# A change to a kernel

A Trainium2 kernel in raw Bass. Each change is traced through the code before it is run; then its result is given, and at the end why.

## The inputs

From the reference program:

~~~python
D_MODEL = 1024
BATCH = 1
SEQ = 1024
DEPTH = 1
GRID_W = 64
CTX_LEN = 256
D_MIX = D_MODEL
GLA_WIDTH = D_MIX // 2
GLA_HEADS = 4
GLA_DV = GLA_WIDTH // GLA_HEADS
GLA_DK = GLA_DV // 2
GLA_QK = GLA_HEADS * GLA_DK
GLA_LOWRANK = 16
GLA_TAU = 16.0
GLA_CHUNK = 64
SC_WIDTH = D_MIX - GLA_WIDTH
D_FF = 2816
EPS = 1e-6
COL_K = 0
COL_V = COL_K + GLA_QK
COL_AF = COL_V + GLA_WIDTH
COL_AB = COL_AF + GLA_LOWRANK
COL_Q = COL_AB + GLA_LOWRANK
COL_OG = COL_Q + GLA_QK
COL_SB = COL_OG + GLA_WIDTH
COL_SC = COL_SB + SC_WIDTH
COL_SX = COL_SC + SC_WIDTH
D_IN = COL_SX + SC_WIDTH
RWKV_HEAD = 64
RWKV_HEADS = 8
RWKV_DIM = RWKV_HEADS * RWKV_HEAD
W_LORA = 64
A_LORA = 64
G_LORA = 128
DECAY_SCALE = math.exp(-0.5)
LNX_EPS = 64e-5
ATT_HEADS = 8
ATT_KV_HEADS = 2
ATT_HEAD = 64
ATT_DIM = ATT_HEADS * ATT_HEAD
KV_DIM = ATT_KV_HEADS * ATT_HEAD
WINDOW = 128
BLOCK = 128
NEG_INF = -1e30
N_EXPERTS = 16
CAPACITY_FACTOR = 2
EXPERT_FF = 1024
NORM_EPS = 1e-6
_drawn_inputs = setup_inputs
def setup_inputs(seed=0):
    out = dict(first_inputs(seed))
    for name, value in second_inputs(seed + 1).items():
        if name != "x":
            out[name + "_2"] = value
    return out
def setup_inputs(seed=0):
    import zlib
    import numpy as np
    out = dict(_drawn_inputs(seed))
    spreads = {}
    factors = {'ctx': 2.711,
     'b_af': 3.37,
     'b_ab': 4.019,
     'g_head': 3.253,
     'b_sc': 8.0,
     'b_cf': 8.0,
     'w_up_f_2': 5.1,
     'w_up_b_2': 5.134,
     'k_k_2': 7.899,
     'k_a_2': 3.494,
     'ln_x_b_2': 8.0,
     'attn_sink_2': 8.0}
    for name, (base, spread) in spreads.items():
        noise = np.random.default_rng([zlib.crc32(name.encode()), seed]).standard_normal(out[name].shape)
        drawn = base * np.exp(spread * noise) if base else spread * noise
        out[name] = jnp.asarray(drawn.astype(out[name].dtype))
    for name, factor in factors.items():
        out[name] = (out[name] * factor).astype(out[name].dtype)
    return out
~~~

## The kernel

This version passes the check below. Parts that the changes do not touch are left out, as marked.

~~~python
from contextlib import ExitStack
import numpy as np
import concourse.bass as bass
import concourse.mybir as mybir
F32 = mybir.dt.float32
F32R = mybir.dt.float32r
U32 = mybir.dt.uint32
ALU = mybir.AluOpType
ACT = mybir.ActivationFunctionType
AX = mybir.AxisListType.X
P = 128
KB = 1024
# ... lines 13 to 15 left out
TT, CTT = T // P, CT // P
# ... lines 17 to 19 left out
LOWR = 16
# ... lines 21 to 26 left out
GRID_W = 64
GRID_H = T // GRID_W
C_K, C_V, C_AF, C_Q = 0, 256, 768, 800
C_OG, C_SB, C_SC, C_SX = 1056, 1568, 2080, 2592
RD, RH, RN = 512, 8, 64
# ... lines 32 to 36 left out
AH, AKV, ADH, WIN = 8, 2, 64, 128
NE, CAP, EF = 16, 128, 1024
NEG = -1e30
LEVELS = 7
M_ID, M_UI, M_US, M_LI, M_LS, M_BO, M_LO = 0, 1, 2, 3, 4, 5, 6
M_UP = M_LO + LEVELS
# ... lines 43 to 46 left out
    low = [(r >> (l + 1) == c >> (l + 1)) & ((r >> l) % 2 == 1) & ((c >> l) % 2 == 0) for l in range(LEVELS)]
# ... lines 48 to 64 left out
        at = 0
# ... lines 66 to 73 left out
    def __init__(self, nc, dram):
        self.nc, self.dram, self.stages = nc, dram, 0
        self.psum = nc.alloc_psum_tensor("psum", [P, 8, 512], F32)
        self.masks = self.at("masks", 0, [P, N_MASKS, P])
        self.pcol = self.at("param_columns", 10.5, [P, 3 * P])
        self.x = self.at("x_stream", 44, [P, TT, D])
    def at(self, name, kb, shape, dtype=F32):
        return self.nc.alloc_sbuf_tensor_at(name, shape, dtype, offset=Core.FIRST + int(kb * KB))
# ... lines 82 to 88 left out
    def mask(self, m):
        return self.masks[:, m, :]
# ... lines 91 to 94 left out
    def __init__(self, core, name):
        self.core, self.nc, self.name = core, core.nc, name
# ... lines 97 to 103 left out
        before = 100 + ((n + 2) % Core.BANKS) * Core.BANK
        if n > 0:
            @opened.gpsimd
            def _(pool):
                pool.sem_clear(range(before, before + Core.BANK))
        self.b = opened
        return self
    def sem(self, name):
        assert len(self.handles) < Core.BANK
        h = self.nc.alloc_semaphore(f"{self.name}_{name}", self.first + len(self.handles))
        self.handles.append(h)
        return h
    def sems(self, *names):
        return [self.sem(n) for n in names]
# ... lines 118 to 129 left out
def high_part(nc, out, src, scale=1.0):
    return nc.scalar.activation(out, src, ACT.Copy, scale=scale)
# ... lines 132 to 139 left out
    nc, dram, ps = core.nc, core.dram, core.psum
# ... lines 141 to 149 left out
    core.ctx = core.at("ctx_tiles", 170, [P, CTT, D])
    core.x0 = core.at("x_tiles", 116, [P, TT, D])
# ... lines 152 to 161 left out
        def _(pool):
            nc.gpsimd.memset(rows[:], 0.0).then_inc(zeroed, 1)
            nc.gpsimd.memset(ones[:], 1.0).then_inc(zeroed, 1)
# ... lines 165 to 262 left out
def stage_norm_turn(core, name, jobs, scratch_kb, store=None, load=()):
    nc, ps = core.nc, core.psum
# ... lines 265 to 272 left out
        rows_in, squares, root_in, rooted, inverse, scaled, normed, turned = s.sems(
            "rows_in", "squares", "root_in", "rooted", "inverse", "scaled", "normed", "turned")
# ... lines 275 to 340 left out
        def _(pool):
            for t, (_, _, shift, _, _) in enumerate(tiles):
                if shift is not None:
                    pool.wait_ge(scaled, t + 1)
                    nc.gpsimd.tensor_tensor(hbuf[:, t % 2], hbuf[:, t % 2], shift, ALU.add).then_inc(normed, 1)
# ... lines 346 to 368 left out
def stage_project_mix(core):
    nc, dram, ps = core.nc, core.dram, core.psum
    w_in = dram["w_in"][0]
    NT = CTT + TT
# ... lines 373 to 378 left out
    low = core.low = core.at("gate_low", 186, [2 * LOWR, NT * P])
# ... lines 380 to 385 left out
        part = core.hT_ctx if t0 < CT else core.hT_x
# ... lines 387 to 539 left out
def stage_gates(core):
    nc, dram, ps = core.nc, core.dram, core.psum
    NT = CTT + TT
# ... lines 543 to 546 left out
    pl = core.pl = core.at("chunk_decay", 10, [P, 4, NT])
# ... lines 548 to 559 left out
        def _(pool):
            nc.gpsimd.memset(wg[:], 0.0).then_inc(zeroed, 1)
            nc.gpsimd.memset(reset[:], 1.0).then_inc(zeroed, 1)
            pool.wait_ge(zeroed, 2)
            nc.gpsimd.memset(reset.ap().rearrange("p (c t) -> p c t", t=CH)[:, :, 0:1], 0.0).then_inc(zeroed, 1)
        @s.b.sync
        def _(sp):
            sp.wait_ge(zeroed, 1)
            sp.dma_start(wg[0:LOWR, 0, :], dram["w_af"][0]).then_inc(w_in, 16)
            sp.dma_start(wg[LOWR:2 * LOWR, 1, :], dram["w_ab"][0]).then_inc(w_in, 16)
# ... lines 570 to 640 left out
    nc, ps = core.nc, core.psum
# ... lines 642 to 644 left out
    kh = core.at("k_hat", 36, [P, 4, P])
    khT = core.at("k_hat_tm", 38, [P, 4, P])
    att = core.at("scores", 40, [P, 2, 4, P])
    vs = core.at("v_chunk", 112, [P, 2, GV])
# ... lines 649 to 652 left out
        zeroed, kh_done, v_staged, qk_staged, turned, khT_done, att_mm, att_done, o_mm, s_mm, s_done, o_out = s.sems(
            "zeroed", "kh_done", "v_staged", "qk_staged", "turned", "khT_done", "att_mm", "att_done", "o_mm", "s_mm",
            "s_done", "o_out")
# ... lines 656 to 678 left out
            def take_turned():
                nc.scalar.activation(khT[:], ps[:, 2, :].rearrange("p (u t) -> p u t", u=4), ACT.Copy
                                     ).then_inc(khT_done, 1)
# ... lines 682 to 748 left out
            def turn():
                for u in U:
                    ins = nc.tensor.transpose(ps[:, 2, u * P:(u + 1) * P], kh[:, u], core.mask(M_ID))
                ins.then_inc(turned, 1)
# ... lines 753 to 802 left out
    nc, ps = core.nc, core.psum
# ... lines 804 to 810 left out
        gain_in, summed, squared, order, rooted, gated, scaled, done, turned, out_done = s.sems(
            "gain_in", "summed", "squared", "order", "rooted", "gated", "scaled", "done", "turned", "out_done")
        @s.b.sync
        def _(sp):
            sp.dma_start(gain[:], dram_row(core.dram["g_head"], DV)).then_inc(gain_in, 16)
        @s.b.gpsimd
        def _(pool):
            pool.wait_ge(gain_in, 16)
            for t in range(TT):
                o = og[:, t].rearrange("p (h n) -> p h n", n=DV)
                nc.gpsimd.tensor_tensor(o, o, gain.ap().unsqueeze(1).to_broadcast([P, NH, DV]), ALU.mult
                                        ).then_inc(gated, 1)
# ... lines 823 to 870 left out
    nc, ps = core.nc, core.psum
# ... lines 872 to 882 left out
        x_in, high, low, used, y_mm, squared, order, rooted, taken, added, stored = s.sems(
            "x_in", "high", "low", "used", "y_mm", "squared", "order", "rooted", "taken", "added", "stored")
# ... lines 885 to 955 left out
            def _(pool):
                pool.wait_ge(x_in, 16)
                for t in range(TT):
                    pool.wait_ge(taken, t + 1)
                    nc.gpsimd.tensor_tensor(x[:, t], x[:, t], y[:], ALU.add).then_inc(added, 1)
# ... lines 961 to 985 left out
def stage_ffn_up(core, hT):
    nc, dram, ps = core.nc, core.dram, core.psum
# ... lines 988 to 996 left out
    with Stage(core, "ffn_up") as s:
        w_in = [s.sem(f"w_in{m}") for m in range(2)]
        high = [s.sem(f"high{m}") for m in range(2)]
        low = [s.sem(f"low{m}") for m in range(2)]
        zeroed, u_mm, g_mm, u_out, order, conv_done, silu_done, ff_done = s.sems(
# ... lines 1002 to 1014 left out
        def _(pe):
            def products(i, before):
# ... lines 1017 to 1029 left out
        def _(pool):
            for j in range(2):
                nc.gpsimd.memset(pad[j][:], 0.0).then_inc(zeroed, 1)
# ... lines 1033 to 1060 left out
        def _(dve):
# ... lines 1062 to 1064 left out
            def conv(i, before, j):
                n, p = i * 2 + (j - 1), 1 - j
                dve.wait_ge(u_out, i * 2 + j)
                for tap in range(9):
                    r, c = divmod(tap, 3)
                    src = pad[p][:, r:r + GRID_H, c:c + GRID_W]
# ... lines 1071 to 1097 left out
    dram = core.dram
    stage_modulation(core)
    rows = core.rows
    core.hT_x = (core.at("mix_x_high", 84, [P, KD, T], F32R), core.at("mix_x_low", 44, [P, KD, T], F32R))
    core.hT_ctx = (core.at("mix_ctx_high", 76, [P, KD, CT], F32R), core.at("mix_ctx_low", 12, [P, KD, CT], F32R))
# ... lines 1103 to 1111 left out
    core.hT2 = (core.at("ffn_high", 132, [P, KD, T], F32R), core.at("ffn_low", 164, [P, KD, T], F32R))
    stage_norm_turn(core, "norm2", [(core.x, TT, rows[:, R_G2], rows[:, R_SH2], core.hT2, 0)], 80)
    stage_ffn_up(core, core.hT2)
    core.x2 = core.at("x_after_ffn", 132, [P, TT, D])
    stage_into_stream(core, "ffn_down", FB, lambda k, g: core.ff[:, k, g * 512:g * 512 + 512],
                      dram["w_down"][0], 164, 180, 12, 196, core.x2, dram["stream"], rows[:, R_GP2], dram["stream"])
def stage_attention_project(core, hT):
    nc, dram, ps = core.nc, core.dram, core.psum
# ... lines 1120 to 1126 left out
    with Stage(core, "att_in") as s:
# ... lines 1128 to 1161 left out
        def _(pool):
            nc.gpsimd.memset(kd[:, :, 0:P], 0.0)
            nc.gpsimd.memset(kd[:, :, P + T:], 0.0)
            nc.gpsimd.memset(v[:, 0], 0.0)
            nc.gpsimd.memset(v[:, TT + 1], 0.0).then_inc(padded, 1)
        @s.b.scalar
        def _(act):
            for n in range(NB):
                act.wait_ge(mm, n + 1)
                dst, scale = (q[:, n], ADH ** -0.5) if n < 4 else (kd[:, n - 4, P:P + T], 1.0)
                nc.scalar.activation(dst, flat[:, 1024 * (n % 4):1024 * (n % 4) + T], ACT.Copy, scale=scale
                                     ).then_inc(out, 1)
        @s.b.vector
        def _(dve):
            for t in range(TT):
                dve.wait_ge(v_mm, t + 1)
                nc.vector.tensor_copy(v[:, t + 1], ps[:, t, 0:P]).then_inc(v_out, 1)
def stage_attention(core):
    nc, dram, ps = core.nc, core.dram, core.psum
# ... lines 1181 to 1190 left out
    with Stage(core, "att") as s:
# ... lines 1192 to 1201 left out
        def _(sp):
            sp.dma_start(bias[:], dram["alibi"]).then_inc(bias_in, 16)
            sp.dma_start(sink[:], dram["attn_sink_2"].to_broadcast([P, AH])).then_inc(sink_in, 16)
# ... lines 1205 to 1278 left out
        def _(dve):
            dve.wait_ge(bias_in, 16)
            dve.wait_ge(sink_in, 16)
            def work(i, before, edge):
# ... lines 1283 to 1307 left out
                for g in range(2):
# ... lines 1309 to 1320 left out
                    nc.vector.tensor_tensor(y[:, 0, 256 * g:256 * g + 256].rearrange("p (h n) -> p h n", h=H),
                                            ps[:, 6, 0:256].rearrange("p (h n) -> p h n", h=H),
                                            stat[:, g, DEN].unsqueeze(2).to_broadcast([P, H, ADH]), ALU.mult
                                            ).then_inc(y_done, 1)
            blocks(dve, work)
def shifted(dst, src, core, block, act, dve, got, half, done, n):
    nc = core.nc
    def on_scalar():
        nc.scalar.activation(dst, src, ACT.Copy, scale=core.keep[:, bass.ds(block, 1)]).then_inc(got, 1)
    def on_vector():
        dve.wait_ge(got, n + 1)
        nc.vector.scalar_tensor_tensor(out=dst[:, 1:T], in0=src[:, 0:T - 1],
                                       scalar=core.pcol[:, bass.ds(block + PCOL["mu_prev_2"], 1)],
                                       in1=dst[:, 1:T], op0=ALU.mult, op1=ALU.add).then_inc(half, 1)
        dve.wait_ge(half, n + 1)
        nc.vector.scalar_tensor_tensor(out=dst[:, 0:T - 1], in0=src[:, 1:T],
# ... lines 1337 to 1342 stand in the diff
    low = core.lows = core.at("rwkv_low", 124, [P, 3, T])
    core.keep = core.at("shift_keep", 10, [P, 16])
    core.one_ka = core.at("one_minus_ka", 10.0625, [P, 4])
    core.yrT = core.at("rwkv_out_cm", 108, [P, 4, T])
    m4 = core.mask4 = core.at("mask_products", 136, [P, 2, 4, P])
    reset = core.reset = core.at("scan_reset", 140, [P, 2, T])
    w = [core.at(f"w_low{n}", 44 + 4 * n, [P, KD, P]) for n in range(3)]
    with Stage(core, "low") as s:
# ... lines 1351 to 1356 stand in the diff
        @s.b.sync
# ... lines 1358 to 1363 stand in the diff
                pe.wait_ge(w_in[n], 16)
                for h in range(2):
                    for k in range(KD):
                        ins = nc.tensor.matmul(ps[:, 2 * n + h, :], w[n][:, k], hT[:, k, 512 * h:512 * h + 512],
                                               start=(k == 0), stop=(k == KD - 1))
                ins.then_inc(mm, 1)
        @s.b.scalar
        def _(act):
            act.wait_ge(keep_done, 1)
            for n in range(3):
                act.wait_ge(mm, n + 1)
                parts[n][0]()
            for n in range(2):
                act.wait_ge(shift, n + 1)
                nc.scalar.activation(low[:, n], low[:, n], funcs[n]).then_inc(act_done, 1)
        @s.b.vector
        def _(dve):
            c = PCOL["mu_prev_2"]
            nc.vector.tensor_tensor(core.keep[:, 0:RB], core.pcol[:, c:c + RB], core.pcol[:, c + RB:c + 2 * RB],
                                    ALU.add).then_inc(keep_half, 1)
# ... lines 1384 to 1395 left out
        def _(pool):
            nc.gpsimd.memset(reset[:], 1.0).then_inc(ones_done, 1)
            pool.wait_ge(ones_done, 1)
            r = reset.ap().rearrange("p d (c t) -> p d c t", t=CH)
            nc.gpsimd.memset(r[:, 0, :, 0:1], 0.0).then_inc(ones_done, 1)
            nc.gpsimd.memset(r[:, 1, :, CH - 1:CH], 0.0).then_inc(ones_done, 1)
def stage_rwkv_prepare(core, hT, pr):
    nc, dram, ps = core.nc, core.dram, core.psum
    flat = ps.ap().rearrange("p b n -> p (b n)")
    bank2 = lambda n: flat[:, 1024 * n:1024 * n + T]
    src = core.src = core.at("chunk_operands", 148, [P, 2, 4, T])
    vc = core.vc = core.at("v_cm", 180, [P, T])
    bonus = core.bonus = core.at("bonus", 184, [P, T])
    pl = core.pl2 = core.at("pair_chunk_decay", 199, [P, 2, TT])
# ... lines 1410 to 1419 left out
    with Stage(core, "prep") as s:
        w_in = [s.sem(f"w_in{n}") for n in range(3)]
        up_in, rkv_mm, w_mm, a_mm, got, half, shift, sg_done, a_done = s.sems(
# ... lines 1423 to 1431 left out
        def _(sp):
            for n in range(3):
                sp.dma_start(w[n][:], weight_columns(dram["w_in_2"][0], pr * P + n * RD, P)).then_inc(w_in[n], 16)
            for m, lower in enumerate(("w_up", "a_up")):
                for d, side in enumerate("fb"):
                    sp.dma_start(up[64 * d:64 * d + 64, m], dram[f"{lower}_{side}_2"][0][:, bass.ds(pr * P, P)]
                                 ).then_inc(up_in, 16)
# ... lines 1439 to 1494 left out
        def _(pool):
            for d in range(2):
                pool.wait_ge(scan_done, d + 1)
                nc.gpsimd.tensor_tensor(src[:, d, 0], b[d][:], sg[d][:], ALU.subtract).then_inc(diff_done, 1)
                pool.wait_ge(kk_done, 1)
                pool.wait_ge(a_done, d + 1)
                nc.gpsimd.tensor_tensor(src[:, d, 3], a[d][:], kk[:], ALU.mult).then_inc(akk_done, 1)
        @s.b.vector
        def _(dve):
# ... lines 1504 to 1517 left out
            for d in range(2):
# ... lines 1519 to 1522 left out
                nc.vector.tensor_tensor(src[:, d, 2], src[:, d, 2], k[:], ALU.mult).then_inc(kd_done, 1)
            dve.wait_ge(kd_done, 2)
            nc.vector.tensor_tensor(t1[:], src[:, 0, 2], src[:, 1, 2], ALU.add).then_inc(sum_kd, 1)
# ... lines 1526 to 1528 left out
            for d in range(2):
                dve.wait_ge(bar_exp, d + 1)
                dve.wait_ge(kk_done, 1)
                nc.vector.tensor_tensor(src[:, d, 0], kk[:], e[:], ALU.mult).then_inc(bar_used, 1)
                dve.wait_ge(p_exp, d + 1)
                end = CH - 1 if d == 0 else 0
                nc.vector.tensor_copy(pl[:, d], src[:, d, 1].rearrange("p (c t) -> p c t", t=CH)[:, :, end]
                                      ).then_inc(pl_done, 1)
                dve.wait_ge(pl_done, d + 1)
                nc.vector.tensor_tensor(src[:, d, 1], src[:, d, 1], r[:], ALU.mult).then_inc(p_used, 1)
                dve.wait_ge(m_exp, d + 1)
                dve.wait_ge(akk_done, d + 1)
                nc.vector.tensor_tensor(src[:, d, 2:4], src[:, d, 2:4], e.ap().unsqueeze(1).to_broadcast([P, 2, T]),
                                        ALU.mult).then_inc(m_used, 1)
# ... lines 1543 to 1607 stand in the diff
                ins = nc.tensor.transpose(ps[:, t // 4, (t % 4) * P:(t % 4 + 1) * P], core.vc[:, t * P:(t + 1) * P],
                                          core.mask(M_ID))
            ins.then_inc(vt_mm, 1)
# ... lines 1611 to 1829 stand in the diff
    G = 2 * TT
    sq = core.at("pair_squares", 44, [P, TT, P])
# ... lines 1832 to 1834 left out
    col = lambda name: core.pcol[:, bass.ds(pr + PCOL[name], 1)]
    by_head = lambda a: a.ap().rearrange("p t (h n) -> p (t h) n", n=RN)
    with Stage(core, "pair_out") as s:
# ... lines 1838 to 1846 stand in the diff
            dve.wait_ge(summed, 1)
            nc.vector.reduce_sum(stat[:, 0], by_head(yf), axis=AX).then_inc(order, 1)
            dve.wait_ge(order, 1)
            nc.vector.tensor_scalar(stat[:, 0], stat[:, 0], 1.0 / RN, None, ALU.mult).then_inc(order, 1)
            dve.wait_ge(order, 2)
            nc.vector.tensor_tensor(by_head(yf), by_head(yf), stat[:, 0].unsqueeze(2).to_broadcast([P, G, RN]),
                                    ALU.subtract).then_inc(centred, 1)
# ... lines 1854 to 1856 left out
            nc.vector.tensor_scalar(stat[:, 1], stat[:, 1], 1.0 / RN, LNX_EPS, ALU.mult, ALU.add).then_inc(order, 1)
# ... lines 1858 to 1863 left out
            nc.vector.tensor_tensor(cm[:], cm[:], core.bonus[:], ALU.add).then_inc(with_bonus, 1)
# ... lines 1865 to 1869 left out
        def _(act):
# ... lines 1871 to 1875 left out
            act.wait_ge(turned, 1)
# ... lines 1877 to 1879 left out
        def _(pe):
# ... lines 1881 to 1886 left out
            for t in range(TT):
                ins = nc.tensor.transpose(ps[:, t // 4, (t % 4) * P:(t % 4 + 1) * P], yf[:, t], core.mask(M_ID))
            ins.then_inc(turned, 1)
def rwkv_pairs(core, hT):
# ... lines 1891 to 1897 stand in the diff
    mt = core.merged = core.at("merged_cm", 124, [P, KD, T])
    hT_split = (core.at("mixers_high", 44, [P, KD, T], F32R), core.at("mixers_low", 76, [P, KD, T], F32R))
# ... lines 1900 to 1903 left out
    core.g_ffn = core.at("gain_ffn", ROW_FFN, [P, D])
    core.g_final = core.at("gain_final", ROW_FINAL, [P, D])
    mixers = (core.yrT, core.yaT)
    with Stage(core, "merge") as s:
        wp_in = [s.sem(f"wp_in{j}") for j in range(2)]
        passed_sp = s.sem("passed_sp")
        wg_in, row_in, h_high, h_low, high, low, g_mm, p_mm, g_out, parts, order = s.sems(
# ... lines 1911 to 2004 left out
def stage_router(core, hT):
    nc, dram, ps = core.nc, core.dram, core.psum
# ... lines 2007 to 2013 left out
    core.vals = core.at("expert_values", 15, [P, NE])
    core.idx = core.at("expert_tokens", 15.25, [P, NE], U32)
    with Stage(core, "router") as s:
        w_in, x_out, mm, order, exp_done, aff_done, turned, affT_done, found, placed, cut, number, back_mm, done = s.sems(
# ... lines 2018 to 2020 left out
        def _(sp):
            sp.dma_start(wr[:], dram["w_router_2"][0].rearrange("(k p) n -> p k n", p=P)).then_inc(w_in, 16)
            sp.dma_start(dram["stream"].rearrange("(t p) d -> p t d", p=P), core.x[:]).then_inc(x_out, 16)
            sp.wait_ge(x_out, 16)
# ... lines 2025 to 2040 left out
        def _(act):
            act.wait_ge(order, 2)
            nc.scalar.activation(aff[:], aff[:], ACT.Exp).then_inc(exp_done, 1)
# ... lines 2044 to 2074 left out
def stage_experts(core):
    nc, dram, ps = core.nc, core.dram, core.psum
# ... lines 2077 to 2081 left out
    hT = core.at("hidden_turned", 64, [P, KD, P])
# ... lines 2083 to 2085 left out
    with Stage(core, "experts") as s:
        w_in = [s.sem(f"w_in{n}") for n in range(6)]
        x_in = [s.sem(f"x_in{j}") for j in range(2)]
        idx_done, x_turned, xT_done, gu_mm, silu_done, hid_done, h_turned, hT_done, w_used, ys_done, y_mm, added = s.sems(
# ... lines 2090 to 2099 left out
        def _(sp):
            def load(i, before, last):
                for j in range(2):
                    for n, name in enumerate(names):
# ... lines 2104 to 2106 left out
                        half = n // 2 if n < 4 else n - 4
                        src = dram[f"exp_w_{name}_2"][0][bass.ds(i * 2 + j, 1)].rearrange(
# ... lines 2109 to 2180 left out
        def _(act):
# ... lines 2182 to 2186 left out
            def work(i, before, last):
                for j in range(2):
# ... lines 2189 to 2196 left out
                    nc.scalar.activation(ys[:, j], ps[:, 6:8, :].rearrange("p b n -> p (b n)"), ACT.Copy,
                                         scale=core.vals[:, bass.ds(i * 2 + j, 1)]).then_inc(ys_done, 1)
# ... lines 2199 to 2217 left out
    nc, dram, x = core.nc, core.dram, core.x
# ... lines 2219 to 2257 left out
def second_block(core):
    dram = core.dram
    hT = core.at("mixers_hT", 76, [P, KD, T])
    core.g_mix = core.at("gain_mix", ROW_MIX, [P, D])
# ... lines 2262 to 2270 left out
    hT = core.at("moe_hT", 76, [P, KD, T])
# ... lines 2272 to 2275 left out
def kernel(**inputs):
# ... lines 2277 to 2284 left out
    dram = {name: nc.dram_tensor(f"in_{name}", a.shape, _mybir.dt.from_np(a.dtype), kind="ExternalInput").ap()
            for name, a in arrays.items()}
    dram["stream"] = nc.dram_tensor("stream", (T, D), F32, kind="Internal").ap()
    dram["hidden"] = nc.dram_tensor("hidden", (T, D), F32, kind="Internal").ap()
    dram["out"] = nc.dram_tensor("out", (1, T, D), F32, kind="ExternalOutput").ap()
    core = Core(nc, dram)
# ... lines 2291 to 2294 left out
~~~

## The check

Each version is built for the chip and then run in the instruction-level simulator with its race detector on. The run must end, and the outputs must be finite and agree with the reference within bounds. A version can fail by a data race, a semaphore race, a deadlock, NaN or inf, wrong values, a read of memory that it has not written, or a refusal by the build. The simulator fills memory that was never written with NaN and refuses most reads of bytes that still belong to an earlier tile. The race detector takes semaphore waits and drains, with what follows from them, as order. Queue order serves between TensorE's matmuls and transposes, except in the row-tile case below; on another engine it does not order a compute instruction's write after an earlier compute instruction's read, whatever the distance. It also counts as data races, when nothing orders them, two engines on one PSUM bank and 32-partition quadrant, reads included; two matmuls from different row tiles of one tiling mode into one bank and quadrant; and two Pool instructions in which different Q7 cores both read or both write the same 16 partitions, the cores being counted from each operand's start partition. A wait on an engine's compute instruction covers its earlier compute instructions. Most reads of SBUF or PSUM bytes last written under another tensor's name are refused, padding included.

## Change 1, to the kernel above

~~~diff
--- before.py
+++ after.py
@@ -1337,6 +1337,8 @@
                                        scalar=core.pcol[:, bass.ds(block + PCOL["mu_next_2"], 1)],
                                        in1=dst[:, 0:T - 1], op0=ALU.mult, op1=ALU.add).then_inc(done, 1)
     return on_scalar, on_vector
+def hT_in_dram(core):
+    return core.dram["hidden"].rearrange("(k p) t -> p k t", p=P)
 def stage_rwkv_low(core, hT):
     nc, dram, ps = core.nc, core.dram, core.psum
     flat = ps.ap().rearrange("p b n -> p (b n)")
@@ -1351,6 +1353,7 @@
         w_in = [s.sem(f"w_in{n}") for n in range(3)]
         keep_half, keep_done, mm, got, half, shift, act_done, const_done, ones_done = s.sems(
             "keep_half", "keep_done", "mm", "got", "half", "shift", "act_done", "const_done", "ones_done")
+        hT_out = s.sem("hT_out")
         funcs = (ACT.Sigmoid, ACT.Tanh, None)
         parts = [shifted(low[:, n], flat[:, 1024 * n:1024 * n + T], core, 12 + n, nc.scalar, nc.vector,
                          got, half, shift, n) for n in range(3)]
@@ -1358,6 +1361,8 @@
         def _(sp):
             for n in range(3):
                 sp.dma_start(w[n][:], weight_columns(dram["w_in_2"][0], (12 + n) * P, P)).then_inc(w_in[n], 16)
+            sp.dma_start(hT_in_dram(core), hT[:]).then_inc(hT_out, 16)
+            sp.wait_ge(hT_out, 16)
         @s.b.tensor
         def _(pe):
             for n in range(3):
@@ -1543,65 +1548,43 @@
                 if d == 0:
                     dve.wait_ge(dots_mm, 1)
                     nc.vector.tensor_tensor(bonus[:], bank2(0), vc[:], ALU.mult).then_inc(bonus_done, 1)
-class Step:
-    def __init__(self, m, base):
-        self.m, self.base, self.half = m, base, base % 2
-    def v(self, per, plus=0):
-        if self.m is None:
-            return self.base * per + plus
-        return self.m * (2 * per) + (self.base * per + plus)
-    def tile(self, d):
-        if d == 0:
-            return self.v(1)
-        return (TT - 1 - self.base) if self.m is None else self.m * -2 + (TT - 1 - self.base)
-    def back(self, n):
-        return None if self.m is None and self.base < n else Step(self.m, self.base - n)
-def chunk_steps(eng, front, both, last):
-    front(Step(None, 0))
-    both(Step(None, 1))
-    with eng.Fori(0, TT // 2 - 1) as m:
-        both(Step(m, 2))
-        both(Step(m, 3))
-    last(Step(None, TT - 1))
 def stage_rwkv_chunks(core):
     nc, ps, src = core.nc, core.psum, core.src
     yd = core.yd = [core.at(f"pair_out{d}", 28 + 4 * d, [P, TT, P]) for d in range(2)]
     vt = core.at("v_pair_tm", 36, [P, TT, P])
-    khT = core.at("hats_turned", 40, [P, 2, 2, 2, P])
-    am = core.at("masked_products", 44, [P, 2, 2, 2, 4, P])
-    xs = core.at("operands_staged", 60, [P, 2, 2, 4, P])
-    tt = core.at("inverse", 68, [P, 2, 2, 4, P])
-    ym = core.at("inverse_step", 190, [P, 2, 2, P])
-    kh = core.at("hats", 192, [P, 2, 2, P])
-    vs = core.at("v_staged", 194, [P, 2, 2, P])
+    am = core.at("masked_products", 40, [P, 4, 2, 2, 4, P])
+    khT = core.at("hats_turned", 72, [P, 4, 2, 2, P])
+    ym = core.at("inverse_step", 80, [P, 2, 2, 2, P])
+    kh = core.at("hats", 84, [P, 2, 2, 2, P])
+    tts = core.at("inverse", 88, [P, 4, 2, 4, P])
     rhs = core.at("u_rhs", 196, [P, 2, 2, RN])
     nu = core.at("minus_u", 197, [P, 2, 2, RN])
     z = core.at("pair_state", 198, [P, 2, RN])
     pl = core.pl2
     MKK, ARK, MKB, ARB = range(4)
     L = LEVELS - 1
+    HEADS, DIRS = range(2), range(2)
+    half_rows = [slice(64 * h, 64 * h + 64) for h in HEADS]
+    def chunk(n, d):
+        return n if d == 0 else TT - 1 - n
+    def operand(n, d, h, kind):
+        c = chunk(n, d)
+        return src[half_rows[h], d, kind, c * P:(c + 1) * P]
+    def tt(n, d):
+        return tts[:, n % 4, d]
+    def chain_bank(n, d):
+        return 4 + 2 * (n % 2) + d
     with Stage(core, "chunks") as s:
-        (vt_mm, vt_out, z_zero, xs_staged, vs_staged, am_mm, am_done, kh_done, kh_mm, khT_done, mkb_mm, t_part,
-         t_done, iy_mm, iy_done, it_mm, rhs_mm, rhs_done, u_mm, u_done, y_mm, y_out, z_mm, z_done) = s.sems(
-            "vt_mm", "vt_out", "z_zero", "xs_staged", "vs_staged", "am_mm", "am_done", "kh_done", "kh_mm",
-            "khT_done", "mkb_mm", "t_part", "t_done", "iy_mm", "iy_done", "it_mm", "rhs_mm", "rhs_done", "u_mm",
-            "u_done", "y_mm", "y_out", "z_mm", "z_done")
-        @s.b.gpsimd
-        def _(pool):
-            def front(n):
-                two = n.back(2)
-                if two is not None:
-                    pool.wait_ge(y_mm, two.v(1, 1))
-                for d in range(2):
-                    ins = nc.gpsimd.tensor_copy(xs[:, n.half, d], src[:, d, :, bass.ds(n.tile(d) * P, P)])
-                ins.then_inc(xs_staged, 1)
-                if two is not None:
-                    pool.wait_ge(z_mm, two.v(1, 1))
-                for d in range(2):
-                    ins = nc.gpsimd.tensor_copy(vs[:, n.half, d:d + 1], vt[:, bass.ds(n.tile(d), 1), :])
-                ins.then_inc(vs_staged, 1)
-            pool.wait_ge(vt_out, 1)
-            chunk_steps(pool, front, front, lambda n: None)
+        (vt_mm, vt_out, z_zero, am_mm, am_done, kh_done, turned, khT_done, t_part, rhs_mm, rhs_done, u_mm, u_done,
+         y_mm, y_out, z_mm, z_done) = s.sems(
+            "vt_mm", "vt_out", "z_zero", "am_mm", "am_done", "kh_done", "turned", "khT_done", "t_part", "rhs_mm",
+            "rhs_done", "u_mm", "u_done", "y_mm", "y_out", "z_mm", "z_done")
+        t_done, iy_mm, iy_done, it_mm = ([s.sem(f"{name}{j}") for j in range(2)]
+                                         for name in ("t_done", "iy_mm", "iy_done", "it_mm"))
+        def t_count(n, l, d):
+            return n // 2 * (2 * L + 2) + 2 * l + d + 1
+        def level_count(n, l, d):
+            return n // 2 * (2 * L) + 2 * (l - 1) + d + 1
         @s.b.tensor
         def _(pe):
             for t in range(TT):
@@ -1611,219 +1594,218 @@
             pe.wait_ge(vt_out, 1)
             pe.wait_ge(z_zero, 1)
             def products(n):
-                one = n.back(1)
-                pe.wait_ge(xs_staged, n.v(1, 1))
-                for d in range(2):
-                    if one is not None or d:
-                        pe.wait_ge(am_done, n.v(2, d))
-                    for h in range(2):
-                        a = slice(64 * h, 64 * h + 64)
-                        right = xs[a, n.half, d, 0:2].rearrange("p k t -> p (k t)")
-                        nc.tensor.matmul(ps[:, h, 0:256], xs[a, n.half, d, 2], right, start=True, stop=True)
-                        ins = nc.tensor.matmul(ps[:, h, 256:512], xs[a, n.half, d, 3], right, start=True, stop=True)
+                for d in DIRS:
+                    if n or d:
+                        pe.wait_ge(am_done, 2 * n + d)
+                    for h in HEADS:
+                        for part, kind in enumerate((2, 3)):
+                            out = ps[:, h, 256 * part:256 * part + 256].rearrange("p (k t) -> p k t", k=2)
+                            ins = nc.tensor.matmul(out, operand(n, d, h, kind), operand(n, d, h, slice(0, 2)),
+                                                   start=True, stop=True)
                     ins.then_inc(am_mm, 1)
-                pe.wait_ge(kh_done, n.v(1, 1))
-                for d in range(2):
-                    if one is not None:
-                        pe.wait_ge(iy_done, n.v(2 * L, d - 1))
+            def turn(n):
+                for d in DIRS:
+                    pe.wait_ge(kh_done, n + 1)
+                    pe.wait_ge(am_done, 2 * n + d + 1)
+                    if n >= 2:
+                        pe.wait_ge(t_done[n % 2], t_count(n - 2, L, d))
+                    b = chain_bank(n, d)
                     for m in range(2):
-                        ins = nc.tensor.transpose(ps[:, 4 + d, 256 + P * m:256 + P * m + P], kh[:, d, m],
-                                                  core.mask(M_ID))
-                    ins.then_inc(kh_mm, 1)
-                for d in range(2):
-                    pe.wait_ge(am_done, n.v(2, d + 1))
-                    if one is not None:
-                        pe.wait_ge(t_done, n.v(2 * L + 2, d - 1))
-                    for h in range(2):
-                        ins = nc.tensor.transpose(ps[:, 6 + d, P * h:P * h + P], am[:, n.half, d, h, MKB],
-                                                  core.mask(M_ID))
-                    ins.then_inc(mkb_mm, 1)
-            def level(n, l):
-                for d in range(2):
-                    pe.wait_ge(t_done, n.v(2 * L + 2, 2 * l + d - 1))
-                    if l == 1:
-                        pe.wait_ge(khT_done, n.v(2, d + 1))
-                    for h in range(2):
-                        ins = nc.tensor.matmul(ps[:, 4 + d, P * h:P * h + P], am[:, n.half, d, h, MKB],
-                                               tt[:, n.half, d, h], start=True, stop=True)
-                    ins.then_inc(iy_mm, 1)
-                for d in range(2):
-                    pe.wait_ge(iy_done, n.v(2 * L, 2 * l + d - 1))
-                    for h in range(2):
+                        nc.tensor.transpose(ps[:, b, 256 + P * m:256 + P * m + P], kh[:, n % 2, d, m], core.mask(M_ID))
+                    for h in HEADS:
+                        ins = nc.tensor.transpose(ps[:, b, P * h:P * h + P], am[:, n % 4, d, h, MKB], core.mask(M_ID))
+                    ins.then_inc(turned, 1)
+            def level(n, l, second):
+                for d in DIRS:
+                    b = chain_bank(n, d)
+                    if not second:
+                        pe.wait_ge(t_done[n % 2], t_count(n, l - 1, d))
+                        if l == 1:
+                            pe.wait_ge(khT_done, 2 * n + d + 1)
+                        for h in HEADS:
+                            ins = nc.tensor.matmul(ps[:, b, P * h:P * h + P], am[:, n % 4, d, h, MKB], tt(n, d)[:, h],
+                                                   start=True, stop=True)
+                        ins.then_inc(iy_mm[n % 2], 1)
+                        continue
+                    pe.wait_ge(iy_done[n % 2], level_count(n, l, d))
+                    for h in HEADS:
                         if l < L:
-                            nc.tensor.matmul(ps[:, 6 + d, P * h:P * h + P], tt[:, n.half, d, 2 + h], ym[:, d, h],
+                            nc.tensor.matmul(ps[:, b, P * h:P * h + P], tt(n, d)[:, 2 + h], ym[:, n % 2, d, h],
                                              start=True, stop=True)
-                        ins = nc.tensor.matmul(ps[:, 6 + d, 256 + P * h:256 + P * h + P], ym[:, d, h],
-                                               tt[:, n.half, d, 2 + h], start=True, stop=True)
-                    ins.then_inc(it_mm, 1)
+                        ins = nc.tensor.matmul(ps[:, b, 256 + P * h:256 + P * h + P], ym[:, n % 2, d, h],
+                                               tt(n, d)[:, 2 + h], start=True, stop=True)
+                    ins.then_inc(it_mm[n % 2], 1)
             def right_side(n):
-                one = n.back(1)
-                if one is not None:
-                    pe.wait_ge(z_done, n.v(1))
-                    pe.wait_ge(y_out, n.v(1))
-                pe.wait_ge(vs_staged, n.v(1, 1))
-                for d in range(2):
-                    for h in range(2):
-                        a = slice(64 * h, 64 * h + 64)
+                if n:
+                    pe.wait_ge(z_done, n)
+                    pe.wait_ge(y_out, n)
+                for d in DIRS:
+                    for h in HEADS:
                         out = ps[:, 2 + h, RN * d:RN * d + RN]
-                        nc.tensor.matmul(out, xs[a, n.half, d, 0], z[a, d], start=True, stop=False)
-                        ins = nc.tensor.matmul(out, am[:, n.half, d, h, MKK], vs[:, n.half, d, a], start=False, stop=True)
+                        nc.tensor.matmul(out, operand(n, d, h, 0), z[half_rows[h], d], start=True, stop=False)
+                        ins = nc.tensor.matmul(out, am[:, n % 4, d, h, MKK], vt[:, chunk(n, d), half_rows[h]],
+                                               start=False, stop=True)
                 ins.then_inc(rhs_mm, 1)
             def solve(n):
-                pe.wait_ge(rhs_done, n.v(1, 1))
-                pe.wait_ge(t_done, n.v(2 * L + 2, 2 * L + 2))
-                for d in range(2):
-                    for h in range(2):
+                pe.wait_ge(rhs_done, n + 1)
+                pe.wait_ge(t_done[n % 2], t_count(n, L, 1))
+                for d in DIRS:
+                    for h in HEADS:
                         at = 256 + RN * (2 * d + h)
-                        ins = nc.tensor.matmul(ps[:, 2, at:at + RN], tt[:, n.half, d, 2 + h], rhs[:, h, d],
+                        ins = nc.tensor.matmul(ps[:, 2, at:at + RN], tt(n, d)[:, 2 + h], rhs[:, h, d],
                                                start=True, stop=True)
                 ins.then_inc(u_mm, 1)
             def outputs(n):
-                pe.wait_ge(u_done, n.v(1, 1))
-                for d in range(2):
-                    for h in range(2):
-                        a = slice(64 * h, 64 * h + 64)
+                pe.wait_ge(u_done, n + 1)
+                for d in DIRS:
+                    for h in HEADS:
                         out = ps[:, 2 + h, P + RN * d:P + RN * d + RN]
-                        nc.tensor.matmul(out, xs[a, n.half, d, 1], z[a, d], start=True, stop=False)
-                        nc.tensor.matmul(out, am[:, n.half, d, h, ARK], vs[:, n.half, d, a], start=False, stop=False)
-                        ins = nc.tensor.matmul(out, am[:, n.half, d, h, ARB], nu[:, d, h], start=False, stop=True)
+                        nc.tensor.matmul(out, operand(n, d, h, 1), z[half_rows[h], d], start=True, stop=False)
+                        nc.tensor.matmul(out, am[:, n % 4, d, h, ARK], vt[:, chunk(n, d), half_rows[h]],
+                                         start=False, stop=False)
+                        ins = nc.tensor.matmul(out, am[:, n % 4, d, h, ARB], nu[:, d, h], start=False, stop=True)
                 ins.then_inc(y_mm, 1)
-                for d in range(2):
-                    for h in range(2):
-                        a = slice(64 * h, 64 * h + 64)
+                for d in DIRS:
+                    for h in HEADS:
+                        a = half_rows[h]
                         out = ps[a, 3, 256 + RN * d:256 + RN * d + RN]
-                        nc.tensor.matmul(out, khT[:, n.half, d, 0, a], vs[:, n.half, d, a], start=True, stop=False)
-                        ins = nc.tensor.matmul(out, khT[:, n.half, d, 1, a], nu[:, d, h], start=False, stop=True)
+                        nc.tensor.matmul(out, khT[:, n % 4, d, 0, a], vt[:, chunk(n, d), a], start=True, stop=False)
+                        ins = nc.tensor.matmul(out, khT[:, n % 4, d, 1, a], nu[:, d, h], start=False, stop=True)
                 ins.then_inc(z_mm, 1)
-            def front(n):
+            for n in range(0, TT, 2):
                 products(n)
+                products(n + 1)
+                turn(n)
+                turn(n + 1)
                 for l in range(1, L + 1):
-                    level(n, l)
-            def both(n):
-                one = n.back(1)
-                products(n)
-                right_side(one)
-                level(n, 1)
-                solve(one)
-                level(n, 2)
-                outputs(one)
-                for l in range(3, L + 1):
-                    level(n, l)
-            def last(n):
+                    for second in (False, True):
+                        level(n, l, second)
+                        level(n + 1, l, second)
+                    if n:
+                        (right_side, solve, outputs)[(l - 1) % 3](n - 2 + (l - 1) // 3)
+            for n in (TT - 2, TT - 1):
                 right_side(n)
                 solve(n)
                 outputs(n)
-            chunk_steps(pe, front, both, last)
         @s.b.scalar
         def _(act):
             act.wait_ge(vt_mm, 1)
             nc.scalar.activation(vt.ap().rearrange("p t n -> p (t n)"), ps[:, 0:2, :].rearrange("p b n -> p (b n)"),
                                  ACT.Copy).then_inc(vt_out, 1)
-            def front(n):
-                one = n.back(1)
-                if one is not None:
-                    act.wait_ge(kh_mm, n.v(2))
-                for d in range(2):
-                    ins = nc.scalar.activation(kh[:, d], src[:, d, 2:4, bass.ds(n.tile(d) * P, P)], ACT.Copy,
-                                               scale=pl[:, d, bass.ds(n.tile(d), 1)])
+            def hats(n):
+                if n >= 2:
+                    act.wait_ge(turned, 2 * (n - 1))
+                for d in DIRS:
+                    c = chunk(n, d)
+                    ins = nc.scalar.activation(kh[:, n % 2, d], src[:, d, 2:4, c * P:(c + 1) * P], ACT.Copy,
+                                               scale=pl[:, d, c:c + 1])
                 ins.then_inc(kh_done, 1)
-                two = n.back(2)
-                for d in range(2):
-                    act.wait_ge(kh_mm, n.v(2, d + 1))
-                    if two is not None and d == 0:
-                        act.wait_ge(z_mm, two.v(1, 1))
-                    nc.scalar.activation(khT[:, n.half, d], ps[:, 4 + d, 256:512].rearrange("p (m t) -> p m t", m=2),
-                                         ACT.Copy).then_inc(khT_done, 1)
+            def take_turned(n):
+                for d in DIRS:
+                    act.wait_ge(t_part, 2 * n + d + 1)
+                    if n >= 4 and d == 0:
+                        act.wait_ge(z_mm, n - 3)
+                    nc.scalar.activation(khT[:, n % 4, d], ps[:, chain_bank(n, d), 256:512].rearrange(
+                        "p (m t) -> p m t", m=2), ACT.Copy).then_inc(khT_done, 1)
             def back(n):
-                one = n.back(1)
-                act.wait_ge(rhs_mm, n.v(1, 1))
-                if one is not None:
-                    act.wait_ge(u_mm, n.v(1))
+                act.wait_ge(rhs_mm, n + 1)
+                if n:
+                    act.wait_ge(u_mm, n)
                 nc.scalar.activation(rhs[:], ps[:, 2:4, 0:P].rearrange("p h (d n) -> p h d n", d=2), ACT.Copy
                                      ).then_inc(rhs_done, 1)
-                act.wait_ge(u_mm, n.v(1, 1))
-                if one is not None:
-                    act.wait_ge(z_mm, n.v(1))
+                act.wait_ge(u_mm, n + 1)
+                if n:
+                    act.wait_ge(z_mm, n)
                 nc.scalar.activation(nu[:], ps[:, 2, 256:512].rearrange("p (d h n) -> p d h n", d=2, h=2), ACT.Copy,
                                      scale=-1.0).then_inc(u_done, 1)
-                act.wait_ge(z_mm, n.v(1, 1))
-                for d in range(2):
-                    out = yd[d][:, bass.ds(n.tile(d), 1), :].rearrange("p a (h n) -> p (a h) n", h=2)
+                act.wait_ge(z_mm, n + 1)
+                for d in DIRS:
+                    out = yd[d][:, chunk(n, d), :].rearrange("p (h n) -> p h n", h=2)
                     ins = nc.scalar.activation(out, ps[:, 2:4, P + RN * d:P + RN * d + RN], ACT.Copy)
                 ins.then_inc(y_out, 1)
-            def both(n):
-                front(n)
-                back(n.back(1))
-            chunk_steps(act, front, both, back)
+            for n in range(0, TT, 2):
+                hats(n)
+                hats(n + 1)
+                take_turned(n)
+                take_turned(n + 1)
+                if n:
+                    back(n - 2)
+                    back(n - 1)
+            back(TT - 2)
+            back(TT - 1)
         @s.b.vector
         def _(dve):
             nc.vector.memset(z[:], 0.0).then_inc(z_zero, 1)
-            def start(n):
-                one, two = n.back(1), n.back(2)
-                for d in range(2):
-                    dve.wait_ge(am_mm, n.v(2, d + 1))
-                    if two is not None and d == 0:
-                        dve.wait_ge(y_mm, two.v(1, 1))
-                    nc.vector.tensor_tensor(am[:, n.half, d].rearrange("p h k t -> p h (k t)"), ps[:, 0:2, :],
+            def mask_products(n):
+                for d in DIRS:
+                    dve.wait_ge(am_mm, 2 * n + d + 1)
+                    if n >= 4 and d == 0:
+                        dve.wait_ge(y_mm, n - 3)
+                    nc.vector.tensor_tensor(am[:, n % 4, d].rearrange("p h k t -> p h (k t)"), ps[:, 0:2, :],
                                             core.mask4[:, d:d + 1].rearrange("p a k t -> p a (k t)").to_broadcast(
                                                 [P, 2, 512]), ALU.mult).then_inc(am_done, 1)
-                for d in range(2):
-                    low = (M_LO, M_UP)
-                    dve.wait_ge(am_done, n.v(2, d + 1))
+            def start(n):
+                low = (M_LO, M_UP)
+                for d in DIRS:
+                    dve.wait_ge(am_done, 2 * n + d + 1)
                     nc.vector.scalar_tensor_tensor(
-                        out=tt[:, n.half, d, 2:4], in0=am[:, n.half, d, :, MKB], scalar=-1.0,
+                        out=tt(n, d)[:, 2:4], in0=am[:, n % 4, d, :, MKB], scalar=-1.0,
                         in1=core.masks[:, low[1 - d]:low[1 - d] + 1, :].to_broadcast([P, 2, P]),
                         op0=ALU.mult, op1=ALU.mult)
-                    dve.wait_ge(mkb_mm, n.v(2, d + 1))
+                    dve.wait_ge(turned, 2 * n + d + 1)
                     nc.vector.scalar_tensor_tensor(
-                        out=tt[:, n.half, d, 0:2], in0=ps[:, 6 + d, 0:256].rearrange("p (h t) -> p h t", h=2),
+                        out=tt(n, d)[:, 0:2], in0=ps[:, chain_bank(n, d), 0:256].rearrange("p (h t) -> p h t", h=2),
                         scalar=-1.0, in1=core.masks[:, low[d]:low[d] + 1, :].to_broadcast([P, 2, P]),
                         op0=ALU.mult, op1=ALU.mult).then_inc(t_part, 1)
-                    dve.wait_ge(t_part, n.v(2, d + 1))
-                    nc.vector.tensor_tensor(tt[:, n.half, d], tt[:, n.half, d],
-                                            core.masks[:, M_ID:M_ID + 1, :].to_broadcast([P, 4, P]), ALU.add
-                                            ).then_inc(t_done, 1)
-            def level(n, l):
-                for d in range(2):
+                    dve.wait_ge(t_part, 2 * n + d + 1)
+                    nc.vector.tensor_tensor(tt(n, d), tt(n, d), core.masks[:, M_ID:M_ID + 1, :].to_broadcast([P, 4, P]),
+                                            ALU.add).then_inc(t_done[n % 2], 1)
+            def mask_level(n, l):
+                for d in DIRS:
                     m = (M_LO, M_UP)[d] + l
-                    dve.wait_ge(iy_mm, n.v(2 * L, 2 * l + d - 1))
-                    if l > 1 or n.back(1) is not None:
-                        dve.wait_ge(it_mm, n.v(2 * L, 2 * l + d - 3))
-                    nc.vector.tensor_tensor(ym[:, d], ps[:, 4 + d, 0:256].rearrange("p (h t) -> p h t", h=2),
+                    dve.wait_ge(iy_mm[n % 2], level_count(n, l, d))
+                    if l > 1 or n >= 2:
+                        dve.wait_ge(it_mm[n % 2], level_count(n, l - 1, d))
+                    nc.vector.tensor_tensor(ym[:, n % 2, d],
+                                            ps[:, chain_bank(n, d), 0:256].rearrange("p (h t) -> p h t", h=2),
                                             core.masks[:, m:m + 1, :].to_broadcast([P, 2, P]), ALU.mult
-                                            ).then_inc(iy_done, 1)
-                for d in range(2):
-                    dve.wait_ge(it_mm, n.v(2 * L, 2 * l + d - 1))
-                    dve.wait_ge(t_done, n.v(2 * L + 2, 2 * l + d - 1))
+                                            ).then_inc(iy_done[n % 2], 1)
+            def join(n, l):
+                for d in DIRS:
+                    dve.wait_ge(it_mm[n % 2], level_count(n, l, d))
+                    dve.wait_ge(t_done[n % 2], t_count(n, l - 1, d))
                     a = slice(0, 4) if l < L else slice(2, 4)
-                    nc.vector.tensor_tensor(tt[:, n.half, d, a], tt[:, n.half, d, a],
-                                            ps[:, 6 + d, a.start * P:512].rearrange("p (k t) -> p k t", t=P),
-                                            ALU.subtract).then_inc(t_done, 1)
+                    nc.vector.tensor_tensor(tt(n, d)[:, a], tt(n, d)[:, a], ps[:, chain_bank(n, d), a.start * P:512]
+                                            .rearrange("p (k t) -> p k t", t=P), ALU.subtract).then_inc(t_done[n % 2], 1)
             def state(n):
-                dve.wait_ge(z_mm, n.v(1, 1))
-                if n.back(1) is not None:
-                    dve.wait_ge(z_done, n.v(1))
-                dve.wait_ge(y_out, n.v(1, 1))
-                for d in range(2):
-                    ins = nc.vector.scalar_tensor_tensor(out=z[:, d], in0=z[:, d], scalar=pl[:, d, bass.ds(n.tile(d), 1)],
+                dve.wait_ge(z_mm, n + 1)
+                if n:
+                    dve.wait_ge(z_done, n)
+                dve.wait_ge(y_out, n + 1)
+                for d in DIRS:
+                    c = chunk(n, d)
+                    ins = nc.vector.scalar_tensor_tensor(out=z[:, d], in0=z[:, d], scalar=pl[:, d, c:c + 1],
                                                          in1=ps[:, 3, 256 + RN * d:256 + RN * d + RN],
                                                          op0=ALU.mult, op1=ALU.add)
                 ins.then_inc(z_done, 1)
-            def front(n):
+            dve.wait_ge(z_zero, 1)
+            for n in range(0, TT, 2):
+                mask_products(n)
+                mask_products(n + 1)
+                if n >= 4:
+                    state(n - 3)
                 start(n)
+                start(n + 1)
                 for l in range(1, L + 1):
-                    level(n, l)
-            def both(n):
-                start(n)
-                level(n, 1)
-                level(n, 2)
-                level(n, 3)
-                state(n.back(1))
-                for l in range(4, L + 1):
-                    level(n, l)
-            dve.wait_ge(z_zero, 1)
-            chunk_steps(dve, front, both, state)
-def stage_rwkv_out(core, pr):
+                    mask_level(n, l)
+                    mask_level(n + 1, l)
+                    if l == 4 and n:
+                        state(n - 2)
+                    join(n, l)
+                    join(n + 1, l)
+            for n in (TT - 3, TT - 2, TT - 1):
+                state(n)
+def stage_rwkv_out(core, hT, pr):
     nc, dram, ps = core.nc, core.dram, core.psum
     flat = ps.ap().rearrange("p b n -> p (b n)")
     yf, yb = core.yd
@@ -1838,9 +1820,12 @@
         gup_in, g_mm, summed, squared, order, rooted, centred, scaled, turned, cm_out, with_bonus, done = s.sems(
             "gup_in", "g_mm", "summed", "squared", "order", "rooted", "centred", "scaled", "turned", "cm_out",
             "with_bonus", "done")
+        hT_in = s.sem("hT_in")
         @s.b.sync
         def _(sp):
             sp.dma_start(gup[:], dram["g_up_2"][0][:, bass.ds(pr * P, P)]).then_inc(gup_in, 16)
+            sp.dma_start(hT[:], hT_in_dram(core)).then_inc(hT_in, 16)
+            sp.wait_ge(hT_in, 16)
         @s.b.vector
         def _(dve):
             nc.vector.tensor_tensor(yf[:], yf[:], yb[:], ALU.add).then_inc(summed, 1)
@@ -1891,7 +1876,7 @@
     with core.nc.Fori(0, RH // 2) as pr:
         stage_rwkv_prepare(core, hT, pr)
         stage_rwkv_chunks(core)
-        stage_rwkv_out(core, pr)
+        stage_rwkv_out(core, hT, pr)
 ROW_MIX, ROW_FFN, ROW_FINAL = 12, 28, 32
 def stage_merge(core, hT):
     nc, dram, ps = core.nc, core.dram, core.psum
~~~

### Trace

1. Hunks in order.
 - `hT_in_dram` views `dram["hidden"]` as `(k p) t -> p k t`.
 - The low stage gains semaphore `hT_out` and a DMA from hT to that view.
 - `Step` and `chunk_steps` go, so the chunk loop is unrolled in Python.
 - Chunk buffers: am 40, khT 72, ym 80, kh 84, tts 88 KiB. xs and vs are removed.
 - The Pool block goes. Semaphores `t_done`, `iy_mm`, `iy_done`, `it_mm` split by parity.
 - PE, ACT and DVE work in pairs of chunks. Chain banks are 4 + 2(n%2) + d.
 - The out stage reloads hT with `hT_in`.

2. Space. am is 4·2·2·4·128·4 = 32768 B, 40 to 72. khT is 8 KiB, 72 to 80. ym is 4 KiB to 84, kh 4 KiB to 88, tts 16 KiB to 104. hT is 32 KiB, 76 to 108, so it is destroyed. yrT starts at 108, src covers 148 to 180, vc 180 to 184. The bytes 40 to 76 were already the old stage's scratch. No other live tensor in the printed lines is hit.

3. Is hT whole at its next read? The low stage stores it before any pair, with `sp.wait_ge(hT_out, 16)`. Each out stage runs `sp.dma_start(hT[:], hT_in_dram(core))` and waits 16, the full count at which the Trainium skill's DMA page says all data has landed. Prepare of the next pair and merge then read bytes last written under `mixers_hT`. The view is 8·128 rows of 1024 columns, both sides F32, so nothing is cast. Could out-stage scratch lie in 76 to 108? hT lived there through the old out stage, so such scratch would already have destroyed it. The lines of `second_block` that order the attention stages are left out.

4. Semaphore count: 17 named plus 8 is 25, against 24 before. `Core.BANK` is hidden, but prepare visibly uses at least 27 (three `w_in`, nine printed names from `up_in` to `a_done`, then scan_done, diff_done, kk_done, akk_done, kd_done, sum_kd, bar_exp, bar_used, p_exp, pl_done, p_used, m_exp, m_used, dots_mm, bonus_done). So 25 fits.

5. Products, banks 0 and 1. n=0, d=0 follows `vt_out`; every other one waits `am_done` ≥ 2n+d. DVE waits `am_mm` ≥ 2n+d+1 and reads both banks. Head h uses rows 64h and bank h, so two 64-row tiles never share a bank. Direct operands: src[64h:64h+64, d, kind, c·128…] is [64,128] stationary and [64,2,128] moving. Output is 256 columns as [128,2,128]. Both halves start on the same partitions, and z uses the same half. Legal.

6. Chain bank, n=0, d=0, bank 4. PE transposes after kh_done 1 and am_done 1, giving turned 1. DVE waits it, reads columns 0:256, gives t_part 1. ACT waits t_part 1 before reading 256:512, so the two readers are serial. PE level 1 waits `t_done[0]` ≥ 1 and `khT_done` ≥ 1. It writes 0:256; DVE masks into ym, giving iy_done[0] 1. PE then overwrites 0:256 and 256:512, and join waits it_mm[0] 1. Level 2 waits t_count(0,1,0)=3, which join level 1 produces. At l=6 the second product writes only 256:512, and join reads `a.start * P` = 256 onward.

7. Reuse of the bank by n=2: `turn(2)` waits t_done[0] ≥ t_count(0,6,0)=13, the last join for d=0. ACT's read was awaited at level 1. ym for n=2, l=1 waits level_count(2,0,0)=12−2+1=11, equal to level_count(0,6,0)=11. For n=6 it is 36−1=35, equal to chunk 4's 24+11.

8. Could four slots be overwritten early? For n=4, DVE waits y_mm ≥ 1, so outputs(0) and solve(0) are finished with am and tt slot 0. Matmuls complete in program order, as the TensorE page says. n=5 needs 2, n=7 needs 4. khT slot 0 waits z_mm ≥ 1. kh at n=2 waits turned ≥ 2, and at n=4 turned ≥ 6, which covers turn(2). The first half of `start` has no increment, but the following `t_part` wait covers it.
 Write-after-write on tt slot 0: PE's solve(0) waited t_count(0,6,1)=14, and y_mm carries that back to DVE.

9. Back part, banks 2 and 3. right_side(n) waits z_done n and y_out n. ACT reads after rhs_mm; solve waits rhs_done; ACT reads bank 2 after u_mm; outputs wait u_done. ACT reads y after z_mm. DVE's `state` waits y_out ≥ n+1 before bank 3, so no ACT–DVE overlap. rhs is reused after u_mm n, nu after z_mm n. The z read by outputs is covered by z_mm. Does one start flag wipe another group's partial sum? Each group's two or three matmuls are issued consecutively in its bank, so no other start falls inside.

10. Deadlock, n=0: PE products 0 and 1 need only mask_products. Turns need ACT's hats. take_turned needs start, which needs turned, which PE has issued by then. At n=2 PE does right_side(0), solve(0), outputs(0) after levels 1 to 3, and right_side(1) after level 4 wants z_done 1. DVE runs state(0) at l=4 after both masks and before the joins. The masks need only iy_mm of level 4; level 4 second needs iy_done. ACT has reached back(0). So it proceeds, and outputs(1) follows level 6. At n=4, mask_products(5) wants y_mm 2, present. Then state(1) gives z_done 2 for right_side(2), and state(2) at l=4 serves right_side(3). ACT's back(1) needs z_mm 2, already issued before products(4).

11. Last: n=6 has state(3) and state(4); mask_products(7) wants y_mm 4, reached in trip 4. PE then runs right_side(6), which wants z_done 6, from DVE's tail state(5). State order is 0,1,…,7, each once. ACT runs back(4), back(5), back(6), back(7).

12. Removed Pool block: its waits on `y_mm` and `z_mm` guarded xs and vs, both gone; PE now reads src and vt, which nothing in this stage overwrites after vt_out. Each semaphore has one incrementing engine, so no wait can be met by a foreign increment. Whether omitted lines still call `chunk_steps` cannot be seen; the printed attention code uses `blocks`.

13. Values: kinds 2 and 3 against 0 and 1 keep the MKK, ARK, MKB, ARB order. chunk(n,1)=7−n equals the old tile. Masks, signs and the level recurrence match the old ones.

14. Weighing: no certain or possible fault was found. The riskiest access is scratch over hT, closed by the DMA reload and `sp.wait_ge(hT_in, 16)`. Next is the shared chain bank, closed by ACT's `t_part` wait and PE's `khT_done` wait. The forecast is a pass, with residual doubt in hidden lines.

Verdict before the run: it passes the check (chance of passing: 87 in 100).

### Result

The version passed the check.

## Why change 1 passed

A near version failed with a data race:

~~~text
PsumBankConflict: PSUM bank conflict (core 0): Activation READ(psum) and the earlier DVE READ(psum) both use PSUM bank 4, partitions 0-31, and nothing orders them: the earlier instruction is DVE instruction #1143 and engine Activation is only synchronized with DVE instructions through #1140.
[cut]
~~~

From that version to this one:

~~~diff
--- before.py
+++ after.py
@@ -1703,5 +1703,5 @@
             def take_turned(n):
                 for d in DIRS:
-                    act.wait_ge(turned, 2 * n + d + 1)
+                    act.wait_ge(t_part, 2 * n + d + 1)
                     if n >= 4 and d == 0:
                         act.wait_ge(z_mm, n - 3)
~~~

The shared chain bank is the tightest place. `chain_bank(n, d)` holds the turned MKB block in columns 0:256 and the turned hats in 256:512, and one `turned` increment releases both. DVE reads the first part in `start`; ACT reads the second in `take_turned`. The old code kept these in separate banks, 6 + d and 4 + d.

ACT's `act.wait_ge(t_part, 2 * n + d + 1)` makes it follow DVE's read, since that read increments `t_part`. DVE's next read of the bank waits on `iy_mm`, and PE's level 1 first waits on `khT_done`, so ACT's read is finished by then.

The near version waited on `turned` instead. ACT and DVE then started from the same PE increment, and the message reports an Activation read and a DVE read of bank 4, partitions 0-31, with ACT synchronized only through DVE #1140 and the read at #1143. That DVE read is likely the `scalar_tensor_tensor` on `ps[:, chain_bank(n, d), 0:256]`; the message does not name the source line.

The deciding rule comes from the check and the message: two engines on one bank and quadrant need an order, even for reads of disjoint columns. The Trainium skill's PSUM page agrees, with such ScalarE and VectorE pairs measured to raise `PSUM_COLLISION`. The near version on a chip was not run.

The trace in hindsight. Step 6 decided it: it makes ACT's read follow DVE's through `t_part` and PE's level 1 follow ACT's through `khT_done`. Step 10 has one false detail: "The masks need only iy_mm of level 4". `mask_level` also waits on `it_mm[n % 2]` for level 3; for n=2, l=4, d=0 that is 17, beside `iy_mm` 19. PE issues that level 3 product earlier, so the progress argument stands. The other counts recount correctly, among them 13 and 14 for `t_done`, 11 and 35 for `it_mm`, and 25 semaphores against 24. Steps 2, 3, 4 and 12 lean partly on left-out lines: live tensors, out-stage scratch, `Core.BANK`, and other callers of `chunk_steps`. The pass settles those doubts for the simulator only.

To carry over. When a change packs two results into one PSUM bank and a single TensorE increment releases both, check that the VectorE and ScalarE reads are ordered against each other, even on disjoint columns, and that the next write or read of the bank waits for the later reader.
